# A change to a kernel

A Trainium2 kernel in Tile. Each change is traced through the code before it is run; then its result is given, and at the end why.

## The inputs

From the reference program:

~~~python
D_MODEL = 1024
BATCH = 1
SEQ = 1024
DEPTH = 1
CHUNK = 128
SG_HEADS = 8
SG_WIDTH = D_MODEL
SG_HEAD_DIM = SG_WIDTH // SG_HEADS
CV_WIDTH = D_MODEL
CV_K = 31
FFN_DIM = 2816
FFN_K = 3
EPS = 1e-6
IN_COLS = 2 * SG_WIDTH + 2 * CV_WIDTH + 2 * D_MODEL
kernel_name = "hybrid_gmlp_conformer_convffn_encoder"
_drawn_inputs = setup_inputs
def setup_inputs(seed: int = 0) -> dict:
    key = jax.random.key(seed)
    ks = jax.random.split(key, 20)
    f32 = jnp.float32
    L, D = DEPTH, D_MODEL
    def nrm(k, shape, scale):
        return jax.random.normal(k, shape, f32) * scale
    return {
        "x": jax.random.normal(ks[0], (BATCH, SEQ, D), f32),
        "norm1_g": 1.0 + nrm(ks[1], (L, D), 0.02),
        "w_in": nrm(ks[2], (L, D, IN_COLS), D ** -0.5),
        "sg_ln_g": 1.0 + nrm(ks[3], (L, SG_WIDTH), 0.02),
        "sg_ln_b": nrm(ks[4], (L, SG_WIDTH), 0.02),
        "sg_w": nrm(ks[5], (L, SG_HEADS, CHUNK, CHUNK), CHUNK ** -0.5),
        "sg_b": 1.0 + nrm(ks[6], (L, SG_HEADS, CHUNK), 0.1),
        "w_a_out": nrm(ks[7], (L, SG_WIDTH, D), SG_WIDTH ** -0.5),
        "cv_dw_w": nrm(ks[8], (L, CV_K, CV_WIDTH), CV_K ** -0.5),
        "cv_dw_b": nrm(ks[9], (L, CV_WIDTH), 0.02),
        "cv_ln_g": 1.0 + nrm(ks[10], (L, CV_WIDTH), 0.02),
        "cv_ln_b": nrm(ks[11], (L, CV_WIDTH), 0.02),
        "w_b_out": nrm(ks[12], (L, CV_WIDTH, D), CV_WIDTH ** -0.5),
        "w_o": nrm(ks[13], (L, D, D), D ** -0.5),
        "norm2_g": 1.0 + nrm(ks[14], (L, D), 0.02),
        "w_up": nrm(ks[15], (L, D, 2 * FFN_DIM), D ** -0.5),
        "ffn_dw_w": nrm(ks[16], (L, FFN_K, FFN_DIM), FFN_K ** -0.5),
        "ffn_dw_b": nrm(ks[17], (L, FFN_DIM), 0.02),
        "w_down": nrm(ks[18], (L, FFN_DIM, D), FFN_DIM ** -0.5),
        "final_g": 1.0 + nrm(ks[19], (D,), 0.02),
    }
def setup_inputs(seed=0):
    import zlib
    import numpy as np
    out = dict(_drawn_inputs(seed))
    spreads = {}
    factors = {'norm1_g': 3.482,
     'sg_ln_g': 8.0,
     'sg_ln_b': 8.0,
     'cv_dw_b': 18.937,
     'cv_ln_g': 62.352,
     'cv_ln_b': 64.0,
     'norm2_g': 12.288,
     'ffn_dw_b': 16.894,
     'final_g': 8.047,
     'sg_b': 3.819}
    for name, (base, spread) in spreads.items():
        noise = np.random.default_rng([zlib.crc32(name.encode()), seed]).standard_normal(out[name].shape)
        drawn = base * np.exp(spread * noise) if base else spread * noise
        out[name] = __import__('jax').numpy.asarray(drawn.astype(out[name].dtype))
    for name, factor in factors.items():
        out[name] = (out[name] * factor).astype(out[name].dtype)
    return out
~~~

## The kernel

This version passes the check below.

~~~python
from collections import deque
from contextlib import ExitStack
import concourse.bass as bass
import concourse.tile as tile
from concourse import mybir
from concourse.masks import make_identity
from concourse._compat import with_exitstack
F32 = mybir.dt.float32
F32R = mybir.dt.float32r
AF = mybir.ActivationFunctionType
ALU = mybir.AluOpType
PSUM = bass.MemoryType.PSUM
DRAM = bass.MemoryType.DRAM
P = 128
D = 1024
S = 1024
KT = 8
HALF = 512
NF = 22
TAPS = 31
PAD = 15
EPS = 1e-6
GROUPS = [list(range(0, 7)), list(range(7, 14)), list(range(14, 22))]
V_N1, V_CW, V_CB, V_CG, V_CBB = 0, 8, 256, 264, 272
V_N2, V_FG, V_FW, V_FB, V_SG, V_SB = 280, 288, 296, 362, 384, 392
NVEC = 400
STEP = 9.8
@with_exitstack
def encoder_block(ctx, tc, xT, w_in, w_v, w_a, w_b, w_o, w_up, w_down, sgT, sgb, vec, out):
    nc = tc.nc
    V, A, PE, SP = nc.vector, nc.scalar, nc.tensor, nc.sync
    ctx.enter_context(tc.manual_schedule(engines={mybir.EngineType.PE}))
    cp = ctx.enter_context(tc.tile_pool(name="cp", bufs=1))
    ap_ = ctx.enter_context(tc.tile_pool(name="ap", bufs=16))
    wp = ctx.enter_context(tc.tile_pool(name="wp", bufs=3))
    sp_ = ctx.enter_context(tc.tile_pool(name="sp", bufs=15))
    pp = ctx.enter_context(tc.tile_pool(name="pp", bufs=4, space=PSUM))
    dp = ctx.enter_context(tc.tile_pool(name="dp", bufs=1, space=DRAM))
    counter = [0]
    def nm(s):
        counter[0] += 1
        return f"{s}{counter[0]}"
    def abig(shape, dt=F32R):
        return ap_.tile(shape, dt, tag="a8", name=nm("a"))
    def sm(shape=(P, S), dt=F32):
        return sp_.tile(list(shape), dt, tag="s4", name=nm("s"))
    def bank2():
        return pp.tile([P, 2, HALF], F32, tag="ps", name=nm("ps"))
    vt = cp.tile([P, NVEC], F32, name="vt")
    ident = cp.tile([P, P], F32, name="ident")
    ones = cp.tile([P, P], F32, name="ones")
    eps = cp.tile([P, 1], F32, name="eps")
    csum = cp.tile([P, S], F32, name="csum")
    def vec_ap(base, i):
        return vt[:, base + i : base + i + 1]
    def split(dst_hi, dst_lo, src):
        A.copy(dst_hi, src)
        V.tensor_tensor(dst_lo, src, dst_hi.bitcast(F32), op=ALU.subtract)
    class Weights:
        def __init__(self):
            self.todo = deque()
            self.ready = deque()
        def add(self, src, shape, pool=None):
            self.todo.append((src, shape, pool))
        def fetch(self):
            if not self.todo:
                return
            src, shape, pool = self.todo.popleft()
            raw = sm(shape)
            SP.dma_start(raw, src)
            full = [shape[0], 2] + list(shape[1:])
            if pool is None:
                w = wp.tile(full, F32R, tag="w8", name=nm("w"))
            else:
                w = abig(full)
            split(w[:, 0], w[:, 1], raw)
            self.ready.append(w)
        def get(self, ahead=2):
            while len(self.ready) < ahead + 1 and self.todo:
                self.fetch()
            return self.ready.popleft()
    W = Weights()
    bg = deque()
    soon = deque()
    def pump(budget):
        while bg and budget > 0:
            cost, fn = bg.popleft()
            fn()
            budget -= cost
    def mm_half(ps, w, rhs, half, ks, first=True, last=True):
        n = len(ks)
        for i, k in enumerate(ks):
            for hw, hx in ((0, 0), (0, 1), (1, 0)):
                PE.matmul(
                    ps[:, half],
                    w[:, hw, k],
                    rhs(k, hx, half),
                    start=first and i == 0 and (hw, hx) == (0, 0),
                    stop=last and i == n - 1 and hw == 1,
                )
    def mm_both(ps, w, rhs, ks):
        n = len(ks)
        for i, k in enumerate(ks):
            if soon and i in (3, 7):
                soon.popleft()()
            for hw, hx in ((0, 0), (0, 1), (1, 0)):
                for half in range(2):
                    PE.matmul(
                        ps[:, half],
                        w[:, hw, k],
                        rhs(k, hx, half),
                        start=i == 0 and (hw, hx) == (0, 0),
                        stop=i == n - 1 and hw == 1,
                    )
    K8 = list(range(KT))
    def by_pair(tiles):
        return lambda k, h, half: tiles[half][k // 2][:, k % 2, h]
    def by_k(tiles):
        return lambda k, h, half: tiles[k][:, h, half * HALF : (half + 1) * HALF]
    def rstd_tok(ssum, dst):
        n = dst.shape[1]
        ps = bank2()
        for q in range(n):
            PE.matmul(ps[:, 0, q : q + 1], ssum[:, q * P : (q + 1) * P], ones[:, 0:1], start=True, stop=True)
        A.activation(dst, ps[:, 0, 0:n], AF.Sqrt, bias=eps, scale=1.0 / D)
        V.reciprocal(dst, dst)
    def rstd_bc(r):
        n = r.shape[1]
        ps = bank2()
        for q in range(n):
            PE.matmul(
                ps[:, q // 4, (q % 4) * P : (q % 4 + 1) * P],
                r[:, q : q + 1].to_broadcast([P, P]),
                ident,
                start=True,
                stop=True,
            )
        return ps.rearrange("p a b -> p (a b)")[:, 0 : n * P]
    def rtile(n):
        return cp.tile([P, n], F32, tag=f"r{n}", name=nm("r"), bufs=3)
    A.dma_start(vt, vec)
    make_identity(nc, ident)
    nc.gpsimd.memset(ones, 1.0)
    nc.gpsimd.memset(eps, EPS)
    WT = [P, KT, P]
    def win(kind, j):
        return w_in[{"u": 0, "a": 8, "g": 16, "ga": 24, "gb": 32}[kind] + j]
    order = [("a", 0), ("g", 0), ("a", 1), ("g", 1), ("a", 2), ("g", 2), ("a", 3), ("g", 3)]
    order += [("v", i) for i in range(8)]
    gates = [("ga", i) for i in range(8)] + [("gb", i) for i in range(8)]
    gi = iter(gates)
    for j in range(4, 8):
        order += [("a", j), ("g", j), next(gi), next(gi)]
    order += list(gi)
    order += [("u", i) for i in range(8)]
    for i, (kind, j) in enumerate(order):
        if kind == "v":
            W.add(w_v[j], [P, 2, HALF])
        else:
            W.add(win(kind, j), WT, "a" if i == 3 else None)
    for j in range(KT):
        W.add(w_a[j], WT)
    for j in range(KT):
        W.add(w_b[j], WT)
    for j in range(KT):
        W.add(w_o[j], WT, "a" if j >= 4 else None)
    for j in range(NF):
        W.add(w_up[j], WT)
        W.add(w_up[NF + j], WT)
        for g, ks in enumerate(GROUPS):
            if j == min(ks[-1] + 1, NF - 1):
                for jj in range(KT):
                    pool = "a" if g == 2 and jj >= 3 else None
                    W.add(w_down[jj, :, ks[0] : ks[-1] + 1], [P, len(ks), P], pool)
    NS = 3
    pss = [bank2() for _ in range(NS)]
    ws = []
    xs, xg = [], []
    ssum = csum
    for k in range(KT):
        if k < NS:
            W.fetch()
            ws.append(W.ready.popleft())
        x = sm()
        SP.dma_start(x, xT[k * P : (k + 1) * P])
        g = abig([P, 2, S])
        A.activation(g[:, 0], x, AF.Copy, scale=vec_ap(V_N1, k))
        V.scalar_tensor_tensor(
            g[:, 1], x, vec_ap(V_N1, k), g[:, 0].bitcast(F32), op0=ALU.mult, op1=ALU.subtract
        )
        xs.append(x)
        xg.append(g)
        q = sm()
        A.activation(q, x, AF.Square)
        if k == 0:
            V.tensor_copy(ssum, q)
        else:
            V.tensor_tensor(ssum, ssum, q, op=ALU.add)
    warm = rtile(1)
    A.activation(warm, eps, AF.Sqrt)
    W.fetch()
    x_rhs = lambda k, h, half: xg[k][:, h, half * HALF : (half + 1) * HALF]
    def start_mm(k, c):
        for hw, hx in ((0, 0), (0, 1), (1, 0)):
            for half in range(2):
                PE.matmul(
                    pss[c][:, half],
                    ws[c][:, hw, k],
                    x_rhs(k, hx, half),
                    start=k == 0 and (hw, hx) == (0, 0),
                    stop=k == KT - 1 and hw == 1,
                )
    rs = sm()
    r1 = rtile(8)
    nT = [None] * KT
    for k in range(KT):
        for c in range(NS):
            start_mm(k, c)
            if (k, c) == (4, 1):
                rstd_tok(ssum, r1)
            if (k, c) == (5, 0):
                A.copy(rs, rstd_bc(r1))
    for k in range(KT):
        V.scalar_tensor_tensor(xs[k], xs[k], vec_ap(V_N1, k), rs, op0=ALU.mult, op1=ALU.mult)
        n = abig([P, 2, S])
        split(n[:, 0], n[:, 1], xs[k])
        nT[k] = n
    n_rhs = by_k(nT)
    conv_d = dp.tile([KT, P, S], F32, name="conv_d")
    pend_a = {}
    def evac_a(ps, j, scale=None):
        t = sp_.tile([P, S + 2 * PAD], F32, tag="s4", name=nm("hb"))
        pend_a[j] = (ps, t)
        V.memset(t[:, 0:PAD], 0.0)
        V.memset(t[:, PAD + S :], 0.0)
        if scale is not None:
            V.tensor_tensor(t[:, PAD : PAD + S], ps.rearrange("p a b -> p (a b)"), scale, op=ALU.mult)
            pend_a[j] = (t[:, PAD : PAD + S], t)
    def evac_g(ps, j, scale=None):
        sg = sm()
        pg = ps.rearrange("p a b -> p (a b)")
        if scale is not None:
            V.tensor_tensor(sg, pg, scale, op=ALU.mult)
            pg = sg
        A.activation(sg, pg, AF.Sigmoid)
        psa, t = pend_a.pop(j)
        if scale is None and len(psa.shape) == 3:
            psa = psa.rearrange("p a b -> p (a b)")
        V.tensor_tensor(t[:, PAD : PAD + S], psa, sg, op=ALU.mult)
        box = {}
        def first():
            box[0], box[1] = sm(), sm()
            A.activation(box[0], t[:, 0:S], AF.Identity, bias=vec_ap(V_CB, j), scale=vec_ap(V_CW, j))
            A.activation(box[1], t[:, 1 : 1 + S], AF.Copy, scale=vec_ap(V_CW, 8 + j))
        def tap(k):
            def run():
                V.scalar_tensor_tensor(
                    box[k % 2], t[:, k : k + S], vec_ap(V_CW, k * 8 + j), box[k % 2], op0=ALU.mult, op1=ALU.add
                )
            return run
        def last():
            V.tensor_tensor(box[0], box[0], box[1], op=ALU.add)
            if j == 0:
                V.tensor_copy(csum, box[0])
            else:
                V.tensor_tensor(csum, csum, box[0], op=ALU.add)
            A.dma_start(conv_d[j], box[0])
        bg.append((0.0, first))
        for k in range(2, TAPS):
            bg.append((1.2, tap(k)))
        bg.append((2.3, last))
    cT = [None] * KT
    def conv_norm():
        mus = {}
        def mean():
            ps = bank2()
            for h in range(2):
                PE.matmul(ps[:, h], ones, csum[:, h * HALF : (h + 1) * HALF], start=True, stop=True)
            mu = sm()
            A.activation(mu, ps.rearrange("p a b -> p (a b)"), AF.Copy, scale=1.0 / D)
            mus["mu"] = mu
            bg.extend((2.3, dev(j)) for j in range(KT))
            bg.append((0.0, lambda: soon.append(var)))
        def load(j):
            mus[j] = sm()
            SP.dma_start(mus[j], conv_d[j])
        def add(j):
            q = mus.pop(("q", j))
            if j == 0:
                V.tensor_copy(csum, q)
            else:
                V.tensor_tensor(csum, csum, q, op=ALU.add)
        def dev(j):
            def run():
                if j == 0:
                    load(0)
                if j < KT - 1:
                    load(j + 1)
                t = mus.pop(j)
                V.tensor_tensor(t, t, mus["mu"], op=ALU.subtract)
                A.dma_start(conv_d[j], t)
                q = mus["q", j] = sm()
                A.activation(q, t, AF.Square)
                if j > 0:
                    add(j - 1)
                if j == KT - 1:
                    add(j)
            return run
        def var():
            mus["r"] = rtile(8)
            rstd_tok(csum, mus["r"])
            soon.append(var2)
        def var2():
            t = sm()
            A.copy(t, rstd_bc(mus["r"]))
            mus["r"] = t
            bg.extend((2.3, fin(j)) for j in range(KT))
        def low(j):
            c, t = mus.pop(("c", j))
            V.tensor_tensor(c[:, 1], t, c[:, 0].bitcast(F32), op=ALU.subtract)
            cT[j] = c
        def fin(j):
            def run():
                if j == 0:
                    load(0)
                if j < KT - 1:
                    load(j + 1)
                t = mus.pop(j)
                V.tensor_tensor(t, t, mus["r"], op=ALU.mult)
                A.activation(t, t, AF.Silu, bias=vec_ap(V_CBB, j), scale=vec_ap(V_CG, j))
                c = abig([P, 2, S])
                A.copy(c[:, 0], t)
                mus["c", j] = c, t
                if j > 0:
                    low(j - 1)
                if j == KT - 1:
                    low(j)
            return run
        soon.append(mean)
    v_d = dp.tile([S, D], F32, name="v_d")
    vst = cp.tile([P, KT, 2, 6], F32, name="vst")
    vmv = cp.tile([P, KT, 2], F32, name="vmv")
    vrs = cp.tile([P, KT], F32, name="vrs")
    vnb = cp.tile([P, KT], F32, name="vnb")
    amat = None
    sgHL = None
    mix_m = [None] * KT
    sg_raw = None
    def sg_setup():
        nonlocal amat, sgHL, sg_raw
        raw = sg_raw = sm([P, KT, P])
        SP.dma_start(raw, sgT)
        sgHL = abig([P, 2, KT, P])
        split(sgHL[:, 0], sgHL[:, 1], raw)
        amat = sm([P, KT, P])
        SP.dma_start(amat, sgb.partition_broadcast(P))
    def sg_bias():
        ps = bank2()
        for h in range(2):
            PE.matmul(ps[:, h], ones, sg_raw[:, 4 * h : 4 * h + 4], start=True, stop=True)
        pv = ps.rearrange("p a (b c) -> p (a b) c", c=P)
        for h in range(KT):
            V.scalar_tensor_tensor(
                amat[:, h], pv[:, h], vec_ap(V_SB, h), amat[:, h], op0=ALU.mult, op1=ALU.add
            )
    def v_block():
        for ch in range(2):
            pss = [bank2() for _ in range(4)]
            for kp in range(4):
                w = W.get()
                for m in range(KT):
                    for kk in range(2):
                        lt = nT[2 * kp + kk]
                        for hx, hw in ((0, 0), (0, 1), (1, 0)):
                            PE.matmul(
                                pss[m // 2][:, m % 2],
                                lt[:, hx, m * P : (m + 1) * P],
                                w[:, hw, kk],
                                start=kp == 0 and kk == 0 and (hx, hw) == (0, 0),
                                stop=kp == 3 and kk == 1 and hx == 1,
                            )
                    if kp == 3 and m % 2 == 1:
                        i = m // 2
                        t = sm([P, 2, HALF])
                        A.activation(t, pss[i], AF.Gelu_apprx_tanh)
                        for mm in range(2):
                            V.bn_stats(vst[:, 2 * i + mm, ch], t[:, mm])
                        A.dma_start(
                            v_d[2 * i * P : (2 * i + 2) * P, ch * HALF : (ch + 1) * HALF].rearrange(
                                "(m p) c -> p m c", p=P
                            ),
                            t,
                        )
                pump(STEP - (6.0 if kp == 3 else 1.2))
        for m in range(KT):
            V.bn_aggr(vmv[:, m], vst[:, m])
        A.activation(vrs, vmv[:, :, 1], AF.Sqrt, bias=eps)
        V.reciprocal(vrs, vrs)
        V.scalar_tensor_tensor(vnb, vmv[:, :, 0], -1.0, vrs, op0=ALU.mult, op1=ALU.mult)
    vhl = {}
    def mix_pre(m):
        t = sm()
        SP.dma_start(t, v_d[m * P : (m + 1) * P])
        A.activation(t, t, AF.Identity, bias=vnb[:, m : m + 1], scale=vrs[:, m : m + 1])
        vh = abig([P, 2, D])
        split(vh[:, 0], vh[:, 1], t)
        vhl[m] = vh
    def mix(m):
        if mix_m[0] is None:
            for i in range(3):
                pr = abig([P, 2, S], F32)
                mix_m[2 * i], mix_m[2 * i + 1] = pr[:, 0], pr[:, 1]
            mix_m[6], mix_m[7] = sm(), sm()
        vh = vhl.pop(m)
        ps = bank2()
        pv = ps.rearrange("p a (b c) -> p (a b) c", c=P)
        for h in range(KT):
            for hx, hw in ((0, 0), (0, 1), (1, 0)):
                PE.matmul(
                    pv[:, h], vh[:, hx, h * P : (h + 1) * P], sgHL[:, hw, h], start=(hx, hw) == (0, 0), stop=hx == 1
                )
        for h in range(KT):
            V.scalar_tensor_tensor(
                mix_m[h][:, m * P : (m + 1) * P], pv[:, h], vec_ap(V_SG, h), amat[:, h], op0=ALU.mult, op1=ALU.add
            )
    gate_d = {k: dp.tile([KT, P, S], F32, name=f"{k}_d") for k in ("ga", "gb")}
    def evac_gate(ps, kind, j):
        t = sm()
        A.activation(t, ps.rearrange("p a b -> p (a b)"), AF.Sigmoid)
        A.dma_start(gate_d[kind][j], t)
    sT = [None] * KT
    def evac_u(ps, j):
        t = sm()
        A.activation(t, ps.rearrange("p a b -> p (a b)"), AF.Gelu_apprx_tanh)
        V.tensor_tensor(t, t, mix_m[j], op=ALU.mult)
        s = abig([P, 2, S])
        split(s[:, 0], s[:, 1], t)
        sT[j] = s
    evac_a(pss[0], 0, rs)
    evac_g(pss[1], 0, rs)
    evac_a(pss[2], 1, rs)
    i = NS
    gate_n = 0
    while i < len(order):
        kind, j = order[i]
        if kind == "v":
            v_block()
            sg_bias()
            i += 8
            continue
        w = W.get()
        ps = bank2()
        mm_both(ps, w, n_rhs, K8)
        if kind == "a":
            evac_a(ps, j)
            cost = 1.2
        elif kind == "g":
            evac_g(ps, j)
            cost = 2.4
        elif kind in ("ga", "gb"):
            evac_gate(ps, kind, j)
            cost = 1.2
            if gate_n < 9:
                cost += 3.4
                if gate_n > 0:
                    mix(gate_n - 1)
                if gate_n < 8:
                    mix_pre(gate_n)
            gate_n += 1
        else:
            evac_u(ps, j)
            cost = 3.5
        if (kind, j) == ("a", 3):
            sg_setup()
        if (kind, j) == ("g", 7):
            bg.append((0.0, conv_norm))
        i += 1
        pump(STEP - cost)
    merged_d = dp.tile([KT, P, S], F32, name="merged_d")
    s_rhs, c_rhs = by_k(sT), by_k(cT)
    for j in range(KT):
        g = sm()
        SP.dma_start(g, gate_d["ga"][j])
        w = W.get()
        ps = bank2()
        mm_both(ps, w, s_rhs, K8)
        V.tensor_tensor(g, g, ps.rearrange("p a b -> p (a b)"), op=ALU.mult)
        A.dma_start(merged_d[j], g)
        pump(STEP - 2.4)
    while bg or soon:
        pump(1e9)
        if soon:
            soon.popleft()()
    mT = [None] * KT
    for j in range(KT):
        g = sm()
        SP.dma_start(g, gate_d["gb"][j])
        ma = sm()
        SP.dma_start(ma, merged_d[j])
        w = W.get()
        ps = bank2()
        mm_both(ps, w, c_rhs, K8)
        V.tensor_tensor(g, g, ps.rearrange("p a b -> p (a b)"), op=ALU.mult)
        V.tensor_tensor(g, g, ma, op=ALU.add)
        mg = abig([P, 2, S])
        split(mg[:, 0], mg[:, 1], g)
        mT[j] = mg
    m_rhs = by_k(mT)
    hT = [None] * KT
    n2 = [[None] * 4 for _ in range(2)]
    def evac_o(ps, j, half, ssum):
        cs = slice(half * HALF, (half + 1) * HALF)
        V.tensor_tensor(hT[j][:, cs], hT[j][:, cs], ps[:, half], op=ALU.add)
        q = sm([P, HALF])
        A.activation(q, hT[j][:, cs], AF.Square)
        if j == 0:
            V.tensor_copy(ssum, q)
        else:
            V.tensor_tensor(ssum, ssum, q, op=ALU.add)
    def norm2(half, r):
        cs = slice(half * HALF, (half + 1) * HALF)
        bc = rstd_bc(r)
        for kp in range(4):
            t = sm([P, 2, HALF])
            for kk in range(2):
                V.scalar_tensor_tensor(
                    t[:, kk], hT[2 * kp + kk][:, cs], vec_ap(V_N2, 2 * kp + kk), bc, op0=ALU.mult, op1=ALU.mult
                )
            n = abig([P, 2, 2, HALF])
            split(n[:, :, 0], n[:, :, 1], t)
            n2[half][kp] = n
    ssums = [csum[:, 0:HALF], csum[:, HALF:S]]
    for j in range(3):
        hT[j] = sm()
        SP.dma_start(hT[j], xT[j * P : (j + 1) * P])
        w = W.get()
        ps = bank2()
        mm_both(ps, w, m_rhs, K8)
        for half in range(2):
            evac_o(ps, j, half, ssums[half])
    tail = []
    for j in range(3, KT):
        hT[j] = sm()
        SP.dma_start(hT[j], xT[j * P : (j + 1) * P])
        w = W.get()
        ps = bank2()
        mm_half(ps, w, m_rhs, 0, K8)
        evac_o(ps, j, 0, ssums[0])
        tail.append((j, w))
    ra, rb = rtile(4), rtile(4)
    for j, w in tail:
        ps = bank2()
        mm_half(ps, w, m_rhs, 1, K8)
        evac_o(ps, j, 1, ssums[1])
        if j == 4:
            rstd_tok(ssums[0], ra)
        if j == 5:
            norm2(0, ra)
    n2_rhs = by_pair(n2)
    fT = {}
    def evac_up(pg, pv, j):
        g = pg.rearrange("p a b -> p (a b)")
        t = sm()
        A.activation(t, g, AF.Identity, bias=vec_ap(V_FB, j), scale=vec_ap(V_FW, NF + j))
        V.scalar_tensor_tensor(
            t[:, 1:S], g[:, 0 : S - 1], vec_ap(V_FW, j), t[:, 1:S], op0=ALU.mult, op1=ALU.add
        )
        V.scalar_tensor_tensor(
            t[:, 0 : S - 1], g[:, 1:S], vec_ap(V_FW, 2 * NF + j), t[:, 0 : S - 1], op0=ALU.mult, op1=ALU.add
        )
        A.activation(t, t, AF.Gelu_apprx_tanh)
        V.tensor_tensor(t, t, pv.rearrange("p a b -> p (a b)"), op=ALU.mult)
        f = abig([P, 2, S])
        split(f[:, 0], f[:, 1], t)
        fT[j] = f
    f_rhs = lambda k, h, half: fT[k][:, h, half * HALF : (half + 1) * HALF]
    def mm_down(ps, w, ks, half):
        n = len(ks)
        for i, k in enumerate(ks):
            for hw, hx in ((0, 0), (0, 1), (1, 0)):
                for hf in half:
                    PE.matmul(
                        ps[:, hf],
                        w[:, hw, i],
                        f_rhs(k, hx, hf),
                        start=i == 0 and (hw, hx) == (0, 0),
                        stop=i == n - 1 and hw == 1,
                    )
    def down(ks):
        for jj in range(KT):
            w = W.get()
            ps = bank2()
            mm_down(ps, w, ks, (0, 1))
            V.tensor_tensor(hT[jj], hT[jj], ps.rearrange("p a b -> p (a b)"), op=ALU.add)
    def up_full(j):
        wg = W.get()
        pg = bank2()
        mm_both(pg, wg, n2_rhs, K8)
        wv = W.get()
        pv = bank2()
        mm_both(pv, wv, n2_rhs, K8)
        evac_up(pg, pv, j)
    w0, w1, p0, p1 = W.get(), W.get(), bank2(), bank2()
    mm_half(p0, w0, n2_rhs, 0, K8)
    rstd_tok(ssums[1], rb)
    mm_half(p1, w1, n2_rhs, 0, K8)
    norm2(1, rb)
    w2, p2 = W.get(ahead=0), bank2()
    mm_half(p2, w2, n2_rhs, 0, K8)
    mm_half(p0, w0, n2_rhs, 1, K8)
    mm_half(p1, w1, n2_rhs, 1, K8)
    evac_up(p0, p1, 0)
    mm_half(p2, w2, n2_rhs, 1, K8)
    w3, p3 = W.get(), bank2()
    mm_both(p3, w3, n2_rhs, K8)
    evac_up(p2, p3, 1)
    for j in range(2, NF):
        up_full(j)
        for g in range(2):
            if j == GROUPS[g][-1] + 1:
                down(GROUPS[g])
    ks = GROUPS[2]
    pieces = [(0, 512), (512, 256), (768, 256)]
    ws = []
    def last_mm(p, jj):
        t0, n = pieces[p]
        if p == 0:
            ws.append(W.get())
        ps = bank2()
        pv = ps[:, 0, 0:n]
        for i, k in enumerate(ks):
            for hw, hx in ((0, 0), (0, 1), (1, 0)):
                PE.matmul(
                    pv,
                    ws[jj][:, hw, i],
                    fT[k][:, hx, t0 : t0 + n],
                    start=i == 0 and (hw, hx) == (0, 0),
                    stop=i == len(ks) - 1 and hw == 1,
                )
        h = hT[jj][:, t0 : t0 + n]
        V.tensor_tensor(h, h, pv, op=ALU.add)
        q = sm([P, n])
        A.activation(q, h, AF.Square)
        sc = csum[:, t0 : t0 + n]
        if jj == 0:
            V.tensor_copy(sc, q)
        else:
            V.tensor_tensor(sc, sc, q, op=ALU.add)
    rr = [rtile(n // P) for _, n in pieces]
    def final_a(p):
        t0, n = pieces[p]
        rstd_tok(csum[:, t0 : t0 + n], rr[p])
    def final_b(p):
        t0, n = pieces[p]
        bc = rstd_bc(rr[p])
        for jj in range(KT):
            h = hT[jj][:, t0 : t0 + n]
            V.scalar_tensor_tensor(h, h, vec_ap(V_FG, jj), bc, op0=ALU.mult, op1=ALU.mult)
            (SP if jj % 2 else A).dma_start(out[jj * P : (jj + 1) * P, t0 : t0 + n], h)
    for p in range(len(pieces)):
        for jj in range(KT):
            last_mm(p, jj)
            if p and jj == 1:
                final_a(p - 1)
            if p and jj == 3:
                final_b(p - 1)
    final_a(len(pieces) - 1)
    final_b(len(pieces) - 1)
def _layout(inputs):
    import numpy as np
    g = {k: np.asarray(v) for k, v in inputs.items()}
    def tiles(w):
        k, n = w.shape
        return np.ascontiguousarray(w.reshape(k // P, P, n // P, P).transpose(2, 1, 0, 3))
    def chan(v):
        v = v.reshape(-1, v.shape[-1] // P, P)
        return v.transpose(2, 0, 1).reshape(P, -1)
    w = g["w_in"][0]
    u, v, a, gg, ga, gb = (w[:, i * D : (i + 1) * D] for i in range(6))
    vec = np.concatenate(
        [
            chan(g["norm1_g"][0]), chan(g["cv_dw_w"][0]), chan(g["cv_dw_b"][0]), chan(g["cv_ln_g"][0]),
            chan(g["cv_ln_b"][0]), chan(g["norm2_g"][0]), chan(g["final_g"]), chan(g["ffn_dw_w"][0]),
            chan(g["ffn_dw_b"][0]), chan(g["sg_ln_g"][0]), chan(g["sg_ln_b"][0]),
        ],
        axis=1,
    )
    return {
        "xT": np.ascontiguousarray(g["x"][0].T),
        "w_in": np.concatenate([tiles(t) for t in (u, a, gg, ga, gb)]),
        "w_v": np.ascontiguousarray(v.reshape(4, 2, P, 2, HALF).transpose(3, 0, 2, 1, 4)).reshape(8, P, 2, HALF),
        "w_a": tiles(g["w_a_out"][0]),
        "w_b": tiles(g["w_b_out"][0]),
        "w_o": tiles(g["w_o"][0]),
        "w_up": tiles(g["w_up"][0]),
        "w_down": tiles(g["w_down"][0]),
        "sgT": np.ascontiguousarray(g["sg_w"][0].transpose(2, 0, 1)),
        "sgb": np.ascontiguousarray(g["sg_b"][0]),
        "vec": np.ascontiguousarray(vec),
    }
def kernel(**inputs):
    import numpy as np
    import concourse.bacc as bacc
    from concourse.bass_utils import run_bass_kernel_spmd
    nc = bacc.Bacc("TRN2", target_bir_lowering=False, num_devices=1, dynamic_dma_scratch_size=2048)
    arrays, args = {}, []
    for name, a in _layout(inputs).items():
        arrays[f"in_{name}"] = a
        args.append(nc.dram_tensor(f"in_{name}", a.shape, mybir.dt.from_np(a.dtype), kind="ExternalInput").ap())
    args.append(nc.dram_tensor("out_dram", (D, S), F32, kind="ExternalOutput").ap())
    with tile.TileContext(nc) as tc:
        encoder_block(tc, *args)
    r = run_bass_kernel_spmd(nc, [arrays], core_ids=[0])
    return np.ascontiguousarray(r.results[0]["out_dram"].T).reshape(1, S, D)
~~~

## The check

Each version is built for the chip and then run in the instruction-level simulator with its race detector on. The run must end, and the outputs must be finite and agree with the reference within bounds. A version can fail by a data race, a semaphore race, a deadlock, NaN or inf, wrong values, a read of memory that it has not written, or a refusal by the build. The simulator fills memory that was never written with NaN and refuses most reads of bytes that still belong to an earlier tile. Tile gives a tile its slot at its first write; tiles of one tag take their slots in the order in which the code first writes them, while other ready work may be reordered; a deadlock over slots is found when the kernel is built.

## Change 1, to the kernel above

~~~diff
--- before.py
+++ after.py
@@ -29,7 +29,7 @@
 def encoder_block(ctx, tc, xT, w_in, w_v, w_a, w_b, w_o, w_up, w_down, sgT, sgb, vec, out):
     nc = tc.nc
     V, A, PE, SP = nc.vector, nc.scalar, nc.tensor, nc.sync
-    ctx.enter_context(tc.manual_schedule(engines={mybir.EngineType.PE}))
+    ctx.enter_context(tc.manual_schedule(engines={V.engine, A.engine, PE.engine, SP.engine}))
     cp = ctx.enter_context(tc.tile_pool(name="cp", bufs=1))
     ap_ = ctx.enter_context(tc.tile_pool(name="ap", bufs=16))
     wp = ctx.enter_context(tc.tile_pool(name="wp", bufs=3))
@@ -59,26 +59,39 @@
     class Weights:
         def __init__(self):
             self.todo = deque()
+            self.raw = deque()
             self.ready = deque()
         def add(self, src, shape, pool=None):
             self.todo.append((src, shape, pool))
-        def fetch(self):
-            if not self.todo:
-                return
+        def issue(self, cuts=()):
             src, shape, pool = self.todo.popleft()
             raw = sm(shape)
-            SP.dma_start(raw, src)
+            edges = [0, *cuts, shape[1]]
+            for a, b in zip(edges, edges[1:]):
+                SP.dma_start(raw[:, a:b], src[:, a:b])
+            self.raw.append((raw, shape, pool))
+        def split(self, cuts=()):
+            raw, shape, pool = self.raw.popleft()
             full = [shape[0], 2] + list(shape[1:])
-            if pool is None:
-                w = wp.tile(full, F32R, tag="w8", name=nm("w"))
-            else:
-                w = abig(full)
-            split(w[:, 0], w[:, 1], raw)
+            w = wp.tile(full, F32R, tag="w8", name=nm("w")) if pool is None else abig(full)
+            edges = [0, *cuts, shape[1]]
+            for a, b in zip(edges, edges[1:]):
+                split(w[:, 0, a:b], w[:, 1, a:b], raw[:, a:b])
             self.ready.append(w)
-        def get(self, ahead=2):
-            while len(self.ready) < ahead + 1 and self.todo:
-                self.fetch()
-            return self.ready.popleft()
+            return w
+        def get(self, ahead=2, raws=1):
+            while (not self.ready) and (self.raw or self.todo):
+                if not self.raw:
+                    self.issue()
+                self.split()
+            w = self.ready.popleft()
+            while len(self.ready) < ahead and (self.raw or self.todo):
+                if not self.raw:
+                    self.issue()
+                self.split()
+            while len(self.raw) < raws and self.todo:
+                self.issue()
+            return w
     W = Weights()
     bg = deque()
     soon = deque()
@@ -179,16 +192,18 @@
     ssum = csum
     for k in range(KT):
         if k < NS:
-            W.fetch()
-            ws.append(W.ready.popleft())
+            W.issue()
         x = sm()
         SP.dma_start(x, xT[k * P : (k + 1) * P])
+        xs.append(x)
+        if k < NS:
+            ws.append(W.split())
+            W.ready.popleft()
         g = abig([P, 2, S])
         A.activation(g[:, 0], x, AF.Copy, scale=vec_ap(V_N1, k))
         V.scalar_tensor_tensor(
             g[:, 1], x, vec_ap(V_N1, k), g[:, 0].bitcast(F32), op0=ALU.mult, op1=ALU.subtract
         )
-        xs.append(x)
         xg.append(g)
         q = sm()
         A.activation(q, x, AF.Square)
@@ -198,7 +213,8 @@
             V.tensor_tensor(ssum, ssum, q, op=ALU.add)
     warm = rtile(1)
     A.activation(warm, eps, AF.Sqrt)
-    W.fetch()
+    W.issue()
+    W.split()
     x_rhs = lambda k, h, half: xg[k][:, h, half * HALF : (half + 1) * HALF]
     def start_mm(k, c):
         for hw, hx in ((0, 0), (0, 1), (1, 0)):
@@ -220,11 +236,13 @@
                 rstd_tok(ssum, r1)
             if (k, c) == (5, 0):
                 A.copy(rs, rstd_bc(r1))
-    for k in range(KT):
-        V.scalar_tensor_tensor(xs[k], xs[k], vec_ap(V_N1, k), rs, op0=ALU.mult, op1=ALU.mult)
-        n = abig([P, 2, S])
-        split(n[:, 0], n[:, 1], xs[k])
-        nT[k] = n
+    for k in range(KT + 1):
+        if k < KT:
+            V.scalar_tensor_tensor(xs[k], xs[k], vec_ap(V_N1, k), rs, op0=ALU.mult, op1=ALU.mult)
+            nT[k] = abig([P, 2, S])
+            A.copy(nT[k][:, 0], xs[k])
+        if k > 0:
+            V.tensor_tensor(nT[k - 1][:, 1], xs[k - 1], nT[k - 1][:, 0].bitcast(F32), op=ALU.subtract)
     n_rhs = by_k(nT)
     conv_d = dp.tile([KT, P, S], F32, name="conv_d")
     pend_a = {}
@@ -243,6 +261,7 @@
             V.tensor_tensor(sg, pg, scale, op=ALU.mult)
             pg = sg
         A.activation(sg, pg, AF.Sigmoid)
+        pump(1.2)
         psa, t = pend_a.pop(j)
         if scale is None and len(psa.shape) == 3:
             psa = psa.rearrange("p a b -> p (a b)")
@@ -270,6 +289,7 @@
             bg.append((1.2, tap(k)))
         bg.append((2.3, last))
     cT = [None] * KT
+    fins = []
     def conv_norm():
         mus = {}
         def mean():
@@ -314,7 +334,7 @@
             t = sm()
             A.copy(t, rstd_bc(mus["r"]))
             mus["r"] = t
-            bg.extend((2.3, fin(j)) for j in range(KT))
+            fins.extend((2.3, fin(j)) for j in range(KT))
         def low(j):
             c, t = mus.pop(("c", j))
             V.tensor_tensor(c[:, 1], t, c[:, 0].bitcast(F32), op=ALU.subtract)
@@ -398,9 +418,11 @@
         V.reciprocal(vrs, vrs)
         V.scalar_tensor_tensor(vnb, vmv[:, :, 0], -1.0, vrs, op0=ALU.mult, op1=ALU.mult)
     vhl = {}
+    def mix_load(m):
+        t = vhl[m] = sm()
+        SP.dma_start(t, v_d[m * P : (m + 1) * P])
     def mix_pre(m):
-        t = sm()
-        SP.dma_start(t, v_d[m * P : (m + 1) * P])
+        t = vhl[m]
         A.activation(t, t, AF.Identity, bias=vnb[:, m : m + 1], scale=vrs[:, m : m + 1])
         vh = abig([P, 2, D])
         split(vh[:, 0], vh[:, 1], t)
@@ -432,9 +454,12 @@
     def evac_u(ps, j):
         t = sm()
         A.activation(t, ps.rearrange("p a b -> p (a b)"), AF.Gelu_apprx_tanh)
+        pump(1.2)
         V.tensor_tensor(t, t, mix_m[j], op=ALU.mult)
         s = abig([P, 2, S])
-        split(s[:, 0], s[:, 1], t)
+        A.copy(s[:, 0], t)
+        pump(1.2)
+        V.tensor_tensor(s[:, 1], t, s[:, 0].bitcast(F32), op=ALU.subtract)
         sT[j] = s
     evac_a(pss[0], 0, rs)
     evac_g(pss[1], 0, rs)
@@ -449,6 +474,15 @@
             i += 8
             continue
         w = W.get()
+        mixing = kind in ("ga", "gb") and gate_n < 10
+        if mixing:
+            if gate_n < 8:
+                mix_load(gate_n)
+            if gate_n > 1:
+                mix(gate_n - 2)
+            if 0 < gate_n < 9:
+                mix_pre(gate_n - 1)
+            gate_n += 1
         ps = bank2()
         mm_both(ps, w, n_rhs, K8)
         if kind == "a":
@@ -460,13 +494,6 @@
         elif kind in ("ga", "gb"):
             evac_gate(ps, kind, j)
             cost = 1.2
-            if gate_n < 9:
-                cost += 3.4
-                if gate_n > 0:
-                    mix(gate_n - 1)
-                if gate_n < 8:
-                    mix_pre(gate_n)
-            gate_n += 1
         else:
             evac_u(ps, j)
             cost = 3.5
@@ -475,36 +502,55 @@
         if (kind, j) == ("g", 7):
             bg.append((0.0, conv_norm))
         i += 1
-        pump(STEP - cost)
+        pump(STEP - cost - (3.4 if mixing else 0.0))
     merged_d = dp.tile([KT, P, S], F32, name="merged_d")
     s_rhs, c_rhs = by_k(sT), by_k(cT)
+    def load(src):
+        t = sm()
+        SP.dma_start(t, src)
+        return t
+    g = load(gate_d["ga"][0])
+    store = None
     for j in range(KT):
-        g = sm()
-        SP.dma_start(g, gate_d["ga"][j])
         w = W.get()
+        nxt = load(gate_d["ga"][j + 1]) if j < KT - 1 else None
         ps = bank2()
         mm_both(ps, w, s_rhs, K8)
+        if store:
+            A.dma_start(*store)
         V.tensor_tensor(g, g, ps.rearrange("p a b -> p (a b)"), op=ALU.mult)
-        A.dma_start(merged_d[j], g)
+        store = merged_d[j], g
+        g = nxt
+        bg.extend(fins)
+        fins.clear()
         pump(STEP - 2.4)
-    while bg or soon:
+    A.dma_start(*store)
+    while bg or soon or fins:
+        bg.extend(fins)
+        fins.clear()
         pump(1e9)
         if soon:
             soon.popleft()()
     mT = [None] * KT
+    def low_m(j, t):
+        V.tensor_tensor(mT[j][:, 1], t, mT[j][:, 0].bitcast(F32), op=ALU.subtract)
+    g, ma = load(gate_d["gb"][0]), load(merged_d[0])
+    late = None
     for j in range(KT):
-        g = sm()
-        SP.dma_start(g, gate_d["gb"][j])
-        ma = sm()
-        SP.dma_start(ma, merged_d[j])
         w = W.get()
+        if j < KT - 1:
+            nxt = load(gate_d["gb"][j + 1]), load(merged_d[j + 1])
         ps = bank2()
         mm_both(ps, w, c_rhs, K8)
         V.tensor_tensor(g, g, ps.rearrange("p a b -> p (a b)"), op=ALU.mult)
         V.tensor_tensor(g, g, ma, op=ALU.add)
-        mg = abig([P, 2, S])
-        split(mg[:, 0], mg[:, 1], g)
-        mT[j] = mg
+        mT[j] = abig([P, 2, S])
+        A.copy(mT[j][:, 0], g)
+        if late:
+            low_m(*late)
+        late = j, g
+        g, ma = nxt
+    low_m(*late)
     m_rhs = by_k(mT)
     hT = [None] * KT
     n2 = [[None] * 4 for _ in range(2)]
@@ -520,15 +566,23 @@
     def norm2(half, r):
         cs = slice(half * HALF, (half + 1) * HALF)
         bc = rstd_bc(r)
-        for kp in range(4):
-            t = sm([P, 2, HALF])
-            for kk in range(2):
-                V.scalar_tensor_tensor(
-                    t[:, kk], hT[2 * kp + kk][:, cs], vec_ap(V_N2, 2 * kp + kk), bc, op0=ALU.mult, op1=ALU.mult
-                )
-            n = abig([P, 2, 2, HALF])
-            split(n[:, :, 0], n[:, :, 1], t)
-            n2[half][kp] = n
+        late = None
+        for kp in range(5):
+            new = None
+            if kp < 4:
+                t = sm([P, 2, HALF])
+                for kk in range(2):
+                    V.scalar_tensor_tensor(
+                        t[:, kk], hT[2 * kp + kk][:, cs], vec_ap(V_N2, 2 * kp + kk), bc, op0=ALU.mult, op1=ALU.mult
+                    )
+                n = abig([P, 2, 2, HALF])
+                A.copy(n[:, :, 0], t)
+                n2[half][kp] = n
+                new = n, t
+            if late:
+                n, t = late
+                V.tensor_tensor(n[:, :, 1], t, n[:, :, 0].bitcast(F32), op=ALU.subtract)
+            late = new
     ssums = [csum[:, 0:HALF], csum[:, HALF:S]]
     for j in range(3):
         hT[j] = sm()
@@ -600,7 +654,7 @@
         pv = bank2()
         mm_both(pv, wv, n2_rhs, K8)
         evac_up(pg, pv, j)
-    w0, w1, p0, p1 = W.get(), W.get(), bank2(), bank2()
+    w0, w1, p0, p1 = W.get(), W.get(ahead=1), bank2(), bank2()
     mm_half(p0, w0, n2_rhs, 0, K8)
     rstd_tok(ssums[1], rb)
     mm_half(p1, w1, n2_rhs, 0, K8)
@@ -609,9 +663,10 @@
     mm_half(p2, w2, n2_rhs, 0, K8)
     mm_half(p0, w0, n2_rhs, 1, K8)
     mm_half(p1, w1, n2_rhs, 1, K8)
+    w3 = W.get(ahead=1)
+    mm_half(p2, w2, n2_rhs, 1, K8)
     evac_up(p0, p1, 0)
-    mm_half(p2, w2, n2_rhs, 1, K8)
-    w3, p3 = W.get(), bank2()
+    p3 = bank2()
     mm_both(p3, w3, n2_rhs, K8)
     evac_up(p2, p3, 1)
     for j in range(2, NF):
~~~

### Trace

1. The hunks, in order.
   - `manual_schedule` now covers V, A, PE and SP; GpSimd stays outside it.
   - `Weights` gains a `raw` deque, with `issue` (SP load into an s4 tile), `split` (into w8 or a8) and a new `get(ahead, raws)`.
   - The start loop puts the x load between issue and split. One more weight follows the loop.
   - The nT loop delays the V subtraction by one k.
   - `evac_g` and `evac_u` call `pump(1.2)` inside.
   - `fins` holds the `fin` items until the merge loop.
   - `mix_load` is added; mix, pre and load move in front of the gate matmul with a new numbering.
   - The merge and `mT` loops prefetch, and delay a store or a subtraction. `norm2` delays its subtraction.
   - The start of the up projection uses `get(ahead=1)` and moves `w3` and `p3`. Tags touched: s4 (15), a8 (16), w8 (3), ps (4).

2. What does manual order add? Each of four engines now follows code order. If every operation depends only on earlier code, the only cycle left is a first write when every slot belongs to a tile with a later reader. The live counts of each tag in code order decide that, so they are taken below. `V.engine` and its siblings are attributes whose definition is not printed; nothing shown speaks against them.

3. Does `split(w[:, 0, a:b], ...)` inside method `split` call itself? A method body does not see class scope, so the name resolves to the outer function. With `cuts=()` the edges are `[0, shape[1]]`: 8 for WT, 2 for w_v, 7 or 8 for w_down. Both slices cover the whole tile, so every byte is written before it is read.

4. Start loop, k=0: `issue`, x load, `split`, `popleft` of that same weight. Three w8 tiles are held and ready is empty. At k=7, s4 holds 8 xs, plus q. The extra weight is order index 3, pool a, giving a8 = 8 xg + 1. All `start_mm` calls precede the nT loop in code, so xg releases before nT needs more than the 7 free slots. PSUM: three `pss` plus one for `rstd_tok`, and `rstd_bc` takes it after the Sqrt read.

5. nT loop: k=0 writes xs[0] and the high half; k=1 writes the high half of nT[1] and then subtracts for nT[0]; k=8 only subtracts for nT[7]. Every low half is written before `n_rhs` is used.

6. `get` at i=3: ready has one tile (pool a), it is popped, two more are split, and one raw stays. Later trip: pop one, ready 1, split one. w8 holds the popped one, the remaining one and the new one, which is 3; the previous weight's matmuls come earlier in code. One s4 tile is always a raw. The queue order equals the `add` order, since both deques are FIFO.

7. s4 through the convolution: pump runs items while the budget stays positive.
   - g1: first plus 1 tap inside, 7 after, so ch0 is at 8. a2: 16. g2: 24. a3: ch0 ends, ch1 at 1. Peak at a3: hb0..3, two boxes, sg_raw, amat, raw = 9.
   - v block: ch1 and ch2 finish, ch3 reaches 4; live hb3, two boxes, sg_raw, amat, raw, plus t.
   - a4, g4: ch3 at 20; ga0: 25; ga1: ch3 done.
   - a5, g5: ch4 at 16. ga2: hb4, hb5, two boxes, amat, raw, t1, t2, mix_m[6], mix_m[7] = 10.
   - g7 adds sg, about 11. The limit is 15, so no cycle arises here.

8. Is the pump inside `evac_g` able to reach its own channel? `bg.append((0.0, first))` comes after the multiply, so only older channels run. At g7 it runs `last` of ch5. No bg item at that stage allocates PSUM, so the `a` bank and the `g` bank make 2 of 4.

9. Mix numbering. Gate 0: `mix_load(0)`. Gate 1: load 1, pre 0. Gate 2: load 2, mix 0, pre 1. Gate 8: mix 6, pre 7. Gate 9 (`gb1`): mix 7 and no pre, since `0 < 9 < 9` is false. `vhl[m]` holds the raw t, then `vh`, and `mix` pops `vh`. All eight mixes precede `u`. a8 at gate 2: nT 8, sgHL 1, vh 1, pr 3 = 13.

10. Conv norm. ch7 ends near gb6, `conv_norm` queues `mean`, and gb7's `mm_both` calls it at i=3, after all `last` items in code. `mean` uses another ps tile, so the open group keeps its bits; the Trainium skill's page "PSUM — Partial Sum Buffer" limits a first-matmul clear to its own bank. gb7 pumps dev 0..3; u0 runs dev 4 and 5 inside and 6 and 7 after, and then queues `var`. u1 calls `var` at i=3 and `var2` at i=7. csum is complete before `rstd_tok(csum, ...)` reads it.

11. a8 in the u phase: with nT 8, u1 gives pr 2 + s 2 = 12, u3 13, u5 14, u6 8+7 = 15. After u7's matmuls nT is no longer read. Had the `fin` items run here, their c tiles would exceed 16; `fins` holds them until the merge loop. There the first two trips run four each: sT 8 + cT 8 = 16, with no pool-a weight ready (the w_o tiles from j=4 come later). It fits exactly.

12. Merge stores: does a delayed store send the wrong tile? `store = merged_d[j], g` binds before `g = nxt`; the tile stays live to its `A.dma_start(*store)`. The final call sends j=7 before `load(merged_d[0])`. s4 there: g, nxt, raw, r and up to three fin tiles, about 7. DRAM tiles are tracked, so load follows store. The page "DMA: Bandwidth & Descriptors" says a shared queue is no order and the completion wait is; the tile dependence supplies that wait.

13. mT loop: at j=7 `nxt` is stale, but `g, ma = nxt` is not used again. Each `late` pair binds its own g; `low_m(*late)` ends with j=7. a8: cT 8 + mT 7 = 15 before the last trip, and cT is read out before mT[7].

14. w_o: the j=7 trip leaves w8 = w_o3, up0, upN0 = 3. a8 at `norm2(0)`: mT 8, w_o6 and w_o7, n2 4 = 14. s4: hT 8, raw, two t, one q = 12 at most. `norm2` trip kp=4 only performs the last subtraction, so all four low halves are written.

15. Up start, the tightest w8 place. Ready [up0, upN0], raw [up1]. First get: pop up0, split up1 (3 tiles; w_o3 was read in the tail). `get(ahead=1)`: pop upN0, ready [up1], nothing split. `w2`: pop up1, `ahead=0`. Then p0 and p1 half 1 retire up0 and upN0. `w3 = get(ahead=1)`: split upN1, then up2, giving up1, upN1, up2 = 3. With `ahead=2` a fourth tile would wait on `w2`, whose second half comes later in code; the argument 1 avoids that. Next get at j=2: up1 and upN1 are finished; up2, upN2, up3 = 3. PSUM: p0, p1, bc, p2 = 4, and p3 follows `evac_up(p0, p1, 0)`.

16. FFN a8: n2 8 + fT 8 = 16 at j=7 and 14; pool-a w_down tiles are split only inside `last_mm`, after n2 is finished: fT 8 + 5 = 13. w8 there: d0, d1, d2, with upN21 retired before d2 is split.

17. Values: tap parity, csum order and matmul order stay as in the base, and the delayed subtractions see unmodified operands. `evac_u`'s t and s are not touched by its pumps.

18. Weighing: no count passes its limit and each read follows its write in code order. The riskiest access is the w8 write for up2 in `w3 = W.get(ahead=1)`, closed by the half-1 matmuls of p0 and p1 standing before it. The remaining doubt is the exact fits of a8 at 16 under strict order on four engines. The forecast is a pass.

Verdict before the run: it passes the check (chance of passing: 84 in 100).

### Result

The version passed the check.

## Why change 1 passed

A near version deadlocked:

~~~text
DeadlockException: Deadlock detected!
Tile w477_5309 (needed by I-5310, InstTensorCopy from kernel.py::57) is waiting for a slot of tag 'w8' of pool 'wp' (bufs=3); all of that tag's slots are held by w444_5051, w449_5087, w475_5304.
If the tiles on a line above must be live at the same time, raise bufs= for their tag or give some of them another tag.
  line 765, in kernel: with tile.TileContext(nc) as tc:
~~~

From that version to this one:

~~~diff
--- before.py
+++ after.py
@@ -655,5 +655,5 @@
         mm_both(pv, wv, n2_rhs, K8)
         evac_up(pg, pv, j)
-    w0, w1, p0, p1 = W.get(), W.get(), bank2(), bank2()
+    w0, w1, p0, p1 = W.get(), W.get(ahead=1), bank2(), bank2()
     mm_half(p0, w0, n2_rhs, 0, K8)
     rstd_tok(ssums[1], rb)
@@ -664,7 +664,8 @@
     mm_half(p0, w0, n2_rhs, 1, K8)
     mm_half(p1, w1, n2_rhs, 1, K8)
+    w3 = W.get(ahead=1)
+    mm_half(p2, w2, n2_rhs, 1, K8)
     evac_up(p0, p1, 0)
-    mm_half(p2, w2, n2_rhs, 1, K8)
-    w3, p3 = W.get(), bank2()
+    p3 = bank2()
     mm_both(p3, w3, n2_rhs, K8)
     evac_up(p2, p3, 1)
~~~

The place most likely to break is the start of the up projection. `manual_schedule` now fixes the order of ACT, VectorE and SP as well as TensorE, and `w8` has three slots.

Entering that line, ready holds up0 and upN0, and raw holds up1. The first `W.get()` splits up1, which fills all three slots. A second plain `W.get()` would split upN1. Its `A.copy` needs a slot, and the first to free is up0's, after `mm_half(p0, w0, n2_rhs, 1, K8)`. Those matmuls read `n2[1]`, written by `norm2(1, rb)`, whose ACT copies stand behind that same `A.copy`. That is a cycle.

The near version's message fits: w477 waits while w444, w449 and w475 hold the slots. The gap between 475 and 477 is the raw tile issued at the end of the first get. `W.get(ahead=1)` finds up1 already ready and splits nothing, so upN1 is first written inside `w3 = W.get(ahead=1)`, after both half-1 groups.

In the kernel before change 1 ACT was not in manual order, so `norm2` copies could go ahead of the waiting split.

The deciding rule, from the code and the message: in fixed engine order, a first write must not wait for a slot whose release needs later work on its own engine.

On a chip. No chip run of this version is shown, and a pass in the simulator leaves that open.

The trace in hindsight. The forecast was right. Step 15 decided it: it counted up0, upN0 and up1 in `w8` and saw that `get(ahead=1)` splits nothing. It never said why a split there would be fatal, namely that up0's half-1 matmuls need ACT work queued behind the split. Step 18 named the `w3` write instead. An extra split there would wait only for `mm_half(p2, w2, n2_rhs, 1, K8)`, which needs no later ACT work, so by the code it stalls rather than closes a cycle (not run). The result settles the doubt about `a8` filled to 16 and about `V.engine`, whose definition step 2 left as not printed.

To carry over. When manual order is extended to the engine that writes prefetched tiles, check at each prefetch with full slots whether the release of the first tile to free needs later work on that same engine; a stall then becomes a deadlock.
